# A change to a kernel

A Trainium2 kernel in Tile for eight cores. Each change is traced through the code before it is run; then its result is given, and at the end why.

## The inputs

From the reference program:

~~~python
D_MODEL = 1024
BATCH = 1
SEQ = 512
DEPTH = 1
N_BRANCH = 4
BRANCH_WIDTH = 512
EPS = 1e-6
Q_BLOCK = 128
GM_GROUPS = 4
GM_CHUNK = 128
GM_GROUP_DIM = BRANCH_WIDTH // GM_GROUPS
DSA_HEADS = 4
DSA_HEAD_DIM = BRANCH_WIDTH // DSA_HEADS
DSA_LATENT = 128
IDX_HEADS = 4
IDX_DIM = 64
TOPK_MAX = 256
CONV_WIDTH = 3
FOX_HEADS = 4
FOX_HEAD_DIM = BRANCH_WIDTH // FOX_HEADS
W = BRANCH_WIDTH
IN_SPLITS = (
    W, W, W,
    W, DSA_LATENT, IDX_HEADS * IDX_DIM, IDX_DIM, IDX_HEADS, W,
    W, W, W, W,
    W, W, W, FOX_HEADS, W,
    N_BRANCH * D_MODEL,
)
IN_WIDTH = sum(IN_SPLITS)
kernel_name = "hybrid_parallel_gated_mixers"
_drawn_inputs = setup_float32
def setup_float32(seed: int = 0) -> dict:
    key = jax.random.key(0)
    ks = jax.random.split(key, 16)
    f32 = jnp.float32
    nrm = lambda k, shp, sc: jax.random.normal(k, shp, f32) * sc
    return {
        'x': nrm(ks[0], (BATCH, SEQ, D_MODEL), 1.0),
        'norm_g': 1.0 + nrm(ks[1], (DEPTH, D_MODEL), 0.05),
        'w_in': nrm(ks[2], (DEPTH, D_MODEL, IN_WIDTH), D_MODEL ** -0.5),
        'gm_ln_g': 1.0 + nrm(ks[3], (DEPTH, W), 0.05),
        'gm_ln_b': nrm(ks[4], (DEPTH, W), 0.02),
        'gm_w_s': nrm(ks[5], (DEPTH, GM_GROUPS, GM_CHUNK, GM_CHUNK), GM_CHUNK ** -0.5),
        'gm_b_s': 1.0 + nrm(ks[6], (DEPTH, GM_GROUPS, GM_CHUNK), 0.1),
        'dsa_kv_g': 1.0 + nrm(ks[7], (DEPTH, DSA_LATENT), 0.05),
        'dsa_w_uk': nrm(ks[8], (DEPTH, DSA_HEADS, DSA_LATENT, DSA_HEAD_DIM), DSA_LATENT ** -0.5),
        'dsa_w_uv': nrm(ks[9], (DEPTH, DSA_HEADS, DSA_LATENT, DSA_HEAD_DIM), DSA_LATENT ** -0.5),
        'conv_w': nrm(ks[10], (DEPTH, CONV_WIDTH, W), CONV_WIDTH ** -0.5),
        'fox_b_f': jax.random.uniform(ks[11], (DEPTH, FOX_HEADS), f32, minval=1.0, maxval=4.0),
        'w_branch': nrm(ks[12], (DEPTH, N_BRANCH, W, D_MODEL), W ** -0.5),
        'w_out': nrm(ks[13], (DEPTH, D_MODEL, D_MODEL), 0.5 * D_MODEL ** -0.5),
        'final_g': 1.0 + nrm(ks[14], (D_MODEL,), 0.05),
    }
def setup_float32(seed=0):
    import zlib
    import numpy as np
    out = dict(_drawn_inputs(seed))
    spreads = {}
    factors = {'gm_ln_g': 8.0, 'gm_ln_b': 51.332, 'gm_b_s': 3.536, 'dsa_kv_g': 8.0, 'fox_b_f': 29.088}
    for name, (base, spread) in spreads.items():
        noise = np.random.default_rng([zlib.crc32(name.encode()), seed]).standard_normal(out[name].shape)
        drawn = base * np.exp(spread * noise) if base else spread * noise
        out[name] = __import__('jax').numpy.asarray(drawn.astype(out[name].dtype))
    for name, factor in factors.items():
        out[name] = (out[name] * factor).astype(out[name].dtype)
    return out
def setup_inputs():
    return {k: jnp.asarray(v).astype(jnp.bfloat16) for k, v in setup_float32(0).items()}
~~~

## The kernel

This version passes the check below. Parts that the changes do not touch are left out, as marked.

~~~python
from concourse import mybir
import concourse.bass as bass
import numpy as np
from concourse.libnrt import PhysicalAddress, get_dma_mask_from_physical, physical_to_logical_core_id
BF = mybir.dt.bfloat16
F32 = mybir.dt.float32
F32R = mybir.dt.float32r
I16 = mybir.dt.int16
AF = mybir.ActivationFunctionType
ALU = mybir.AluOpType
GROUPS = [list(range(8))]
BIG = 2.0 ** 100
SCALE = 128.0 ** -0.5
NB = 16
def input_shard_spec():
    g = ("core_b", "hbm")
    return {
        "x": (None, ("core_a", "core_b", "hbm"), None),
        "gm_w_s": (None, g, None, None),
        "gm_b_s": (None, g, None),
        "gm_ln_g": (None, g),
        "gm_ln_b": (None, g),
        "fox_b_f": (None, g),
    }
def _chip_cores(arm, node):
    cores = range(arm % 128 // 8 * 8, arm % 128 // 8 * 8 + 8)
    return {physical_to_logical_core_id(k, node) % 8: k for k in cores}
def _positions():
    i = np.arange(128)
    pos = np.zeros((8, 128, 3), np.float32)
    for r in range(8):
        pos[r, :, 0] = 64 * r + i % 64
        for qt in range(2):
            pos[r, :, 1 + qt] = 256 * qt + 64 * (i // 32) + 32 * (r // 4) + i % 32
    return pos
def kernel(tc, ins, outs):
# ... lines 37 to 39 left out
    win = ins["w_in"][0].rearrange("(k p) c -> p k c", p=128)
    v, s, t, g = nc.vector, nc.scalar, nc.tensor, nc.gpsimd
    E = mybir.EngineType
    with tc.sbuf_pool(name="sb", bufs=1) as pool, tc.psum_pool(name="ps", bufs=1) as pp, tc.manual_schedule(
        engines={E.PE, E.Activation, E.DVE, E.Pool, E.SP}
    ):
        def T(name, shape, dt=BF, tag=None, bufs=1):
            if tag is None:
                return pool.tile(shape, dt, name=name)
            return pool.tile(shape, dt, name=name, tag=tag, bufs=bufs)
        def F2(name, shape=(128, 512)):
            return T(name, list(shape), F32, "f2k", 8)
        def P(name, shape, dt, tag, bufs):
            return pp.tile(list(shape), dt, name=name, tag=tag, bufs=bufs)
        def pj(name, shape=(128, 512), dt=F32):
            return P(name, shape, dt, "pj", 3)
        def at(name, shape=(128, 512), dt=F32):
            return P(name, shape, dt, "at", 2)
        def sm(name, shape=(128, 512), dt=F32):
            return P(name, shape, dt, "sm", 1)
        def br(name, shape=(128, 512), dt=F32):
            return P(name, shape, dt, "br", 2)
        def gate(dst):
            g.memset(dst[(slice(0, 1),) * len(dst.shape)], 0.0)
        def load(dst, src):
            nc.sync.dma_start(out=dst, in_=src)
        x_hr = T("x_hr", [128, 512])
        load(x_hr[0:64, :], ins["x"][0][:, 0:512])
        nc.scalar.dma_start(out=x_hr[64:128, :], in_=ins["x"][0][:, 512:1024])
        warm = T("warm", [128, 512])
# ... lines 70 to 78 left out
        identb = T("identb", [128, 128])
# ... lines 80 to 89 left out
        pid = nc.sync.partition_id()
        h_i = pid % 4
# ... lines 92 to 95 left out
        load(pos[:], pos_d[bass.ds(pid, 1), :, :].rearrange("a p c -> (a p) c"))
        def wtile(name, n):
            return T(name, [128, 8, n])
        def wload(w, expr, n):
            load(w[:], win[:, :, bass.ds(expr, n)])
        w_dk = wtile("w_dk", 128)
# ... lines 102 to 112 left out
        cst = T("cst", [128, 8, 2, 66])
        g.memset(cst[:, 0, :, 0:2], 0.0)
        lsx = T("lsx", [128, 8], F32)
# ... lines 116 to 121 left out
        tri = trit[:]
# ... lines 123 to 128 left out
        zq_r = T("zq_r", [128, 8, 2, 64])
        c_r = T("c_r", [128, 8, 2, 66])
        g_r = T("g_r", [128, 8, 4, 64])
# ... lines 132 to 136 left out
        with tc.collective(replica_groups=GROUPS, shared_outs=shared, sems=10) as cc:
            def a2a(i, dst, src):
                cc.remote_dma_broadcast_einops(dst, src, remote_sem=cc.sems[i], rearrange="R p (S f) -> S p R f")
            def recv(i, tile):
                cc.wait_inc(cc.sems[i], 16, acquire=[tile[:]])
# ... lines 142 to 182 left out
            for hf in range(2):
                recv(hf, hall[hf])
            v.tensor_tensor(out=lo[:], in0=xg[:], in1=hi[:], op=ALU.subtract)
            w_dv = T("w_dv", [128, 8, 129])
            gate(w_dv[:])
            load(w_dv[:, :, 0:128], win[:, :, bass.ds(6084 + h_i * 128, 128)])
            load(w_dv[:, :, 128:129], win[:, :, bass.ds(6596 + h_i, 1)])
            def H(k):
                return hall[k // 4][:, k % 4].rearrange("p r f -> p (r f)")
            c_ps = br("c_ps", (64, 128))
            sp_p = at("sp_p", (64, 324))
            def mm_sp(x, o, c0, n, start, stop):
                for k in range(8):
                    t.matmul(o, lhsT=x[:, k, :], rhs=w_sp[k // 4][:, k % 4, c0:c0 + n], start=start and k == 0, stop=stop and k == 7)
            mm_sp(hi, c_ps[:], 0, 128, True, True)
            mm_sp(hi, sp_p[:, 256:324], 384, 68, True, False)
            mm_sp(lo, sp_p[:, 256:324], 384, 68, False, True)
            mm_sp(hi, sp_p[:, 0:256], 128, 256, True, False)
            mm_sp(lo, sp_p[:, 0:256], 128, 256, False, True)
            cj = T("cj", [64, 128])
            cs = T("cs", [64, 1], F32)
            s.activation(out=cj[:], in_=c_ps[:], func=AF.Square, scale=rstd[0:64, :], accum_out=cs[:])
            cms = T("cms", [64, 1], F32)
            g.tensor_scalar(out=cms[:], in0=cs[:], scalar1=1.0 / 128, scalar2=1e-6, op0=ALU.mult, op1=ALU.add)
            crs = T("crs", [64, 1], F32)
            g.tensor_tensor(out=crs[:], in0=cms[:], in1=mhalf[0:64, 0:1], op=ALU.pow)
            tin = T("tin", [64, 1280])
            kif = T("kif", [64, 64], F32)
            def q4(ap):
                return ap.rearrange("p (h f) -> p h f", h=4).unsqueeze(2).to_broadcast([64, 4, 2, 64])
            def q5(ap):
                return ap.rearrange("p (h d f) -> p h d f", h=4, d=2)
            cr2 = T("cr2", [64, 1], F32)
            v.tensor_tensor(out=cr2[:], in0=crs[:], in1=rstd[0:64, :], op=ALU.mult)
            v.scalar_tensor_tensor(out=tin[:, 0:128], in0=c_ps[:], scalar=cr2[:], in1=kvg[0:64, :], op0=ALU.mult, op1=ALU.mult)
            v.tensor_scalar(out=kif[:], in0=sp_p[:, 256:320], scalar1=rstd[0:64, :], scalar2=None, op0=ALU.mult)
            v.tensor_copy(out=tin[:, 128:192], in_=kif[:])
            v.tensor_tensor(out=tin[:, 192:256], in0=kif[:], in1=tin[:, 128:192], op=ALU.subtract)
            tt_p = sm("tt_p", (128, 10, 64), BF)
            for j in (0, 1):
                t.transpose(tt_p[:, j, :], tin[:, 128 * j:128 * j + 128], identb[0:64, 0:64])
            tsend = T("tsend", [128, 2, 64])
            v.tensor_copy(out=tsend[:], in_=tt_p[:, 0:2, :])
            cc.remote_dma_broadcast_einops(
                tall[:].rearrange("p x s -> p (x s)"), tsend[:].rearrange("p x f -> p (x f)"),
                remote_sem=cc.sems[2], repeat="R p (j f) -> S p (j R f)", sizes=dict(f=64))
            recv(2, tall)
            s.copy(out=q5(tin[:, 256:768]), in_=q4(sp_p[:, 0:256]))
            kd_p = pj("kd_p")
            def mm_kd(k0):
                for k in range(k0, k0 + 4):
                    t.matmul(kd_p[:], lhsT=w_dk[:, k, :], rhs=H(k), start=k == 0, stop=k == 7)
            mm_kd(0)
            kdT = T("kdT", [128, 512])
            w_av = wtile("w_av", 128)
            gate(w_av[:])
            wload(w_av, 512 + h_i * 128, 128)
            w_zq = wtile("w_zq", 256)
            wload(w_zq, 1024 + pid * 256 + p_i * 452 + ((pid // 2) % 2) * p_i * 3588, 256)
            w_dq = wtile("w_dq", 128)
            wload(w_dq, 5060 + h_i * 128, 128)
            bff = T("bff", [128, 1])
            load(bff[:], ins["fox_b_f"][0].partition_broadcast(128))
            w_au = wtile("w_au", 128)
            wload(w_au, h_i * 128, 128)
            w_g = [T("w_g%d" % i, [128, 8, 256]) for i in range(2)]
            for i in range(2):
                wload(w_g[i], 7112 + 256 * i + pid * 512, 256)
            gws = T("gws", [128, 128])
            load(gws[:], ins["gm_w_s"][0, 0])
            gbs = T("gbs", [1, 128])
            load(gbs[:], ins["gm_b_s"][0])
            lng = T("lng", [128, 128])
            load(lng[:], ins["gm_ln_g"][0].partition_broadcast(128))
            lnb = T("lnb", [128, 128])
            load(lnb[:], ins["gm_ln_b"][0].partition_broadcast(128))
            w_c = wtile("w_c", 256)
            wload(w_c, 3012 + pid * 256, 256)
            v.tensor_tensor(out=q5(tin[:, 768:1280]), in0=q4(sp_p[:, 0:256]), in1=q5(tin[:, 256:768]), op=ALU.subtract)
            for j in range(2, 10):
                t.transpose(tt_p[:, j, :], tin[:, 128 * j:128 * j + 128], identb[0:64, 0:64])
            qiT = T("qiT", [128, 8, 64])
            v.tensor_copy(out=qiT[:], in_=tt_p[:, 2:10, :])
            wsel = T("wsel", [128, 2], F32)
            for i in range(2):
                v.tensor_copy(out=wsel[64 * i:64 * i + 64, :], in_=sp_p[:, 320 + 2 * i:322 + 2 * i])
            wd = [T("wd%d" % i, [128, 128], F32) for i in range(2)]
            for i in range(2):
                v.tensor_scalar(out=wd[i][:], in0=i2, scalar1=wsel[:, i:i + 1], scalar2=None, op0=ALU.mult)
            c01 = T("c01", [128, 512])
            cneg = T("cneg", [128, 512])
            v.tensor_scalar(out=c01[:], in0=kidx[:], scalar1=pos[:, 0:1], scalar2=None, op0=ALU.is_le)
            v.tensor_scalar(out=cneg[:], in0=kidx[:], scalar1=pos[:, 0:1], scalar2=-32768.0, op0=ALU.is_gt, op1=ALU.mult)
            mm_kd(4)
            hp = T("hp", [128, 8, 8, 32])
            for i in range(2):
                v.tensor_copy(
                    out=hp[:, 4 * i:4 * i + 4],
                    in_=hall[i][:].rearrange("p k r (a f) -> p k r a f", a=2)[:, :, :, bass.ds(vp, 1), :].rearrange("p k r a f -> p k r (a f)"))
            def HP(k):
                return hp[:, k].rearrange("p r f -> p (r f)")
# ... lines 284 to 298 left out
            def mm_vd(kb):
                for k in range(8):
                    t.matmul(vd_p[kb // 2][:, kb % 2, :], lhsT=H(k)[:, 128 * kb:128 * kb + 128], rhs=w_dv[:, k, :], start=k == 0, stop=k == 7)
# ... lines 302 to 322 left out
            R = {}
            queues = {e: [] for e in ("PE", "ACT", "DVE", "POOL", "SP")}
            done = set()
            def op(eng, name, deps=()):
                def reg(fn):
                    queues[eng].append((name, tuple(deps), fn))
                    return fn
                return reg
            def flush():
                while any(queues.values()):
                    moved = False
                    for e in queues:
                        while queues[e] and all(d in done for d in queues[e][0][1]):
                            nm, _, fn = queues[e].pop(0)
                            fn()
                            done.add(nm)
                            moved = True
                    assert moved, {e: q[0][:2] for e, q in queues.items() if q}
# ... lines 341 to 347 left out
            ls, pre = lsx[:, 0:4], lsx[:, 4:8]
            wb = {n: T("wb%d" % n, [128, 4, 1024]) for n in range(4)}
            w_uk = T("w_uk", [128, 4, 128])
            w_uv = T("w_uv", [128, 4, 128])
            cw = T("cw", [128, 3, 4])
            cw12 = T("cw12", [12, 128])
            fg = T("fg", [128, 512])
            w_o = [T("w_o%d" % i, [128, 2, 1024]) for i in range(4)]
            wov = ins["w_out"][0].rearrange("(k p) c -> p k c", p=128)
            def wb_load(n):
                load(wb[n][:], ins["w_branch"][0, n].rearrange("(w p) d -> p w d", p=128))
            @op("SP", "ld1", ["gate1"])
            def _():
                load(w_uk[:], ins["dsa_w_uk"][0].rearrange("h l d -> l h d"))
                load(cw12[:], ins["conv_w"][0].rearrange("j (b p) -> (j b) p", p=128))
                wb_load(2)
            @op("SP", "ld2", ["gate2"])
            def _():
                wb_load(0)
                load(w_uv[:], ins["dsa_w_uv"][0].rearrange("h l d -> l h d"))
                wb_load(3)
            @op("SP", "ld3", ["gate3"])
            def _():
                wb_load(1)
            @op("SP", "ld3b", ["gate3b"])
            def _():
                for i in range(3):
                    load(w_o[i][:], wov[:, 2 * i:2 * i + 2, :])
            @op("SP", "ld4", ["gate4"])
            def _():
                for hf in range(2):
                    load(fg[64 * hf:64 * hf + 64, :], ins["final_g"][512 * hf:512 * hf + 512].partition_broadcast(64))
                load(w_o[3][:], wov[:, 6:8, :])
            def mm8(out_, lhs, rhs):
                for k in range(8):
                    t.matmul(out_, lhsT=lhs(k), rhs=rhs(k), start=k == 0, stop=k == 7)
            @op("PE", "va")
            def _():
                p = R["va"] = pj("va_p", (128, 4, 128))
                for c in range(4):
                    mm8(p[:, c, :], lambda k: H(k)[:, 128 * c:128 * c + 128], lambda k: w_av[:, k, :])
            def pe_proj(name, w, off):
                @op("PE", name)
                def _():
                    p = R[name] = pj(name + "_p")
                    mm8(p[:], lambda k: w[:, k, off:off + 128], H)
            def pe_half(name, w):
                @op("PE", name)
                def _():
                    p = R[name] = pj(name + "_p", (128, 256))
                    mm8(p[:], lambda k: w[:, k, :], HP)
# ... lines 399 to 403 left out
            def _():
                p = R["cum"] = sm("cum_p", (128, 4))
                t.matmul(p[:], lhsT=tri, rhs=ls, start=True, stop=False)
                t.matmul(p[:], lhsT=ones_f[:], rhs=pre, start=False, stop=True)
            pe_proj("g0", w_g[0], 0)
            @op("PE", "ck", ["cumb"])
            def _():
                p = R["ck"] = sm("ck_p")
                for kb in range(4):
                    t.matmul(p[:, 128 * kb:128 * kb + 128], lhsT=R["cumb"][:, kb, :], rhs=ident, start=True, stop=True)
            pe_proj("g1", w_g[0], 128)
            @op("PE", "ws", ["ld1"])
            def _():
                p = R["ws"] = br("wsT_p", (128, 128), BF)
                t.transpose(p[:], gws[:], identb[:])
                p = R["cwp"] = br("cw_p", (128, 12), BF)
                t.transpose(p[:], cw12[:], identb[0:12, 0:12])
            pe_proj("c0", w_c, 0)
            pe_proj("c1", w_c, 128)
            @op("PE", "lgd", ["qdT"])
            def _():
                R["lgd"] = []
                for qt in range(2):
                    nk = 256 * (qt + 1)
                    lg = (sm, br)[qt]("lgd%d" % qt, (128, nk))
                    t.matmul(lg[:], lhsT=R["qdT"][:, 128 * qt:128 * qt + 128], rhs=kdT[:, 0:nk], start=True, stop=True)
                    R["lgd"].append(lg)
            @op("PE", "uk", ["ld1"])
            def _():
                p = R["uk"] = pj("ukT_p", (128, 4, 128), BF)
                for i in range(4):
                    t.transpose(p[:, i, :], w_uk[:, i, :], identb[:])
            @op("PE", "cn")
            def _():
                p = R["cn"] = pj("cn_p", (128, 4, 128), BF)
                for i in range(4):
                    t.transpose(p[:, i, :], tall[:, 0, 128 * i:128 * i + 128], identb[:])
            pe_proj("g2", w_g[1], 0)
            @op("PE", "ql", ["ukT", "zq_send"])
            def _():
                p = R["ql"] = pj("ql_p", (128, 4, 64))
                for i in range(4):
                    t.matmul(p[:, i, :], lhsT=R["ukT"][:, i, :], rhs=zf[:, 4 + i, :], start=True, stop=True)
            @op("PE", "lgb", ["qlT"])
            def _():
                R["lgb"] = []
                for j in range(2):
                    lg = at("lgb%d" % j)
                    t.matmul(lg[:], lhsT=R["qlT"][:, 128 * j:128 * j + 128], rhs=tall[:, 0, :], start=True, stop=True)
                    R["lgb"].append(lg)
            pe_proj("g3", w_g[1], 128)
            def pe_pt(nm, nk):
                @op("PE", nm + "_pt", [nm + "_e", nm + "_dg"])
                def _():
                    p = R[nm + "_pt"] = pj(nm + "_pt", (128, nk // 128, 128))
                    for kb in range(nk // 128):
                        t.matmul(p[:, kb, :], lhsT=R[nm + "_e"][:, 128 * kb:128 * kb + 128], rhs=R[nm + "_dg"][:], start=True, stop=True)
            def pe_yd(qt):
                @op("PE", "yd%d" % qt, ["d%d_ptb" % qt])
                def _():
                    p = R["yd%d" % qt] = br("yd_p%d" % qt, (128, 128))
                    nb = 2 * (qt + 1)
                    for kb in range(nb):
                        t.matmul(p[:], lhsT=vd[:, kb, :], rhs=R["d%d_ptb" % qt][:, kb, :], start=kb == 0, stop=kb == nb - 1)
            def pe_ol(j):
                @op("PE", "ol%d" % j, ["b%d_ptb" % j])
                def _():
                    p = R["ol%d" % j] = at("ol_p%d" % j, (128, 128))
                    for kb in range(4):
                        t.matmul(p[:], lhsT=R["cnat"][:, kb, :], rhs=R["b%d_ptb" % j][:, kb, :], start=kb == 0, stop=kb == 3)
            def pe_branch(n, y):
                @op("PE", "br%d" % n, [y, "wb%d" % n])
                def _():
                    p = R["br%d" % n] = br("b_p%d" % n, (128, 8, 64))
                    for j in range(8):
                        for w in range(4):
                            t.matmul(p[:, j, :], lhsT=wb[n][:, w, 128 * j:128 * j + 128], rhs=R[y][:, w, :], start=w == 0, stop=w == 3)
# ... lines 481 to 487 left out
            def _():
                p = R["mix"] = br("mix_p", (128, 4, 64))
                t.matmul(p[:].rearrange("p c f -> p (c f)"), lhsT=ones_r[:], rhs=R["gbsp"][:].rearrange("p c r f -> p (c r f)"), start=True, stop=False)
                for c in range(4):
                    t.matmul(p[:, c, :], lhsT=R["vn"][:, c, :], rhs=R["wsTp"][:].rearrange("p r f -> p (r f)"), start=False, stop=c == 3)
# ... lines 493 to 495 left out
            def _():
                p = R["o"] = at("o_p", (128, 4, 64))
                for i in range(4):
                    t.matmul(p[:, i, :], lhsT=w_uv[:, i, :], rhs=R["ol"][:, 64 * i:64 * i + 64], start=True, stop=True)
# ... lines 500 to 504 left out
            def _():
                R["br1"] = [br("b_p1%d" % i, (128, 4, 64)) for i in range(2)]
                for j in range(8):
                    for w in range(4):
                        t.matmul(R["br1"][j // 4][:, j % 4, :], lhsT=wb[1][:, w, 128 * j:128 * j + 128], rhs=R["yb"][:, w, :], start=w == 0, stop=w == 3)
            def act_copy(name, dep, mk, src=None):
                @op("ACT", name, [dep])
                def _():
                    d = R[name] = mk()
                    s.copy(out=d[:], in_=(src or (lambda: R[dep][:]))())
            @op("ACT", "vas", ["va"])
            def _():
                s.copy(out=vas[:], in_=R["va"][:])
            @op("ACT", "fl", ["fa"])
            def _():
                fe = T("fe", [128, 4], F32)
                s.activation(out=fe[:], in_=R["fa"][:], func=AF.Exp)
                R["fl"] = T("fl", [128, 4], F32)
                s.activation(out=R["fl"][:], in_=fe[:], func=AF.Ln, bias=1.0)
            def act_z(b):
                @op("ACT", "zst%d" % b, ["z%d" % b])
                def _():
                    s.copy(out=zst[:, :, b, :], in_=R["z%d" % b][:].rearrange("p (r f) -> p r f", r=8))
            def act_g(b):
                @op("ACT", "gst%d" % b, ["g%d" % b])
                def _():
                    s.activation(out=gst[:, :, b, :], in_=R["g%d" % b][:].rearrange("p (r f) -> p r f", r=8), func=AF.Tanh, scale=0.5)
            def act_c(b):
                @op("ACT", "cst%d" % b, ["c%d" % b])
                def _():
                    cv = R["c%d" % b][:].rearrange("p (r f) -> p r f", r=8)
                    s.copy(out=cst[:, :, b, 2:66], in_=cv)
                    s.copy(out=cst[:, 1:8, b, 0:2], in_=cv[:, 0:7, 62:64])
# ... lines 538 to 544 left out
            def _():
                R["cks"] = F2("cks")
                s.mul(R["cks"][:], R["ck"][:], -1.0 / SCALE)
            act_g(1)
            @op("ACT", "vn0", ["nmr"])
            def _():
                R["vn0"] = F2("vn0", (128, 4, 128))
                for c in range(4):
                    s.activation(out=R["vn0"][:, c, :], in_=vas[:, c, :], func=AF.Identity, scale=R["ar"][:, c:c + 1], bias=R["nmr"][:, c:c + 1])
            act_c(0)
            @op("ACT", "zt", ["zq_send"])
            def _():
                z = R["zt"] = T("zt", [128, 16, 64])
                s.activation(out=z[:, 0:4, :], in_=zf[:, 0:4, :], func=AF.Tanh, scale=0.5)
                s.activation(out=z[:, 8:16, :], in_=zf[:, 8:16, :], func=AF.Tanh, scale=0.5)
# ... lines 560 to 562 left out
            def act_exp(nm, nk):
                @op("ACT", nm + "_e", [nm + "_lo"])
                def _():
                    e = R[nm + "_e"] = T(nm + "_e", [128, nk], BF, "ex", 3)
                    z = R[nm + "_z"] = T(nm + "_z", [128, 2], F32)
                    s.activation(out=e[:], in_=R[nm + "_lo"][:], func=AF.Exp, bias=R[nm + "_m"][:, 1:2], scale=SCALE, accum_out=z[:, 0:1])
# ... lines 569 to 573 left out
            def _():
                R["ct"] = T("ct", [128, 4, 64])
                s.activation(out=R["ct"][:], in_=cf[:, 12:16, 2:66], func=AF.Tanh, scale=0.5)
            def act_pt(nm, nk):
                act_copy(nm + "_ptb", nm + "_pt", lambda: T(nm + "_ptb", [128, nk // 128, 128]))
            def act_yd(qt):
                @op("ACT", "ydT%d" % qt, ["yd%d" % qt])
                def _():
                    if qt == 0:
                        R["ydT"] = T("ydT", [128, 256])
                    s.copy(out=R["ydT"][:, 128 * qt:128 * qt + 128], in_=R["yd%d" % qt][:])
            act_exp("b0", 512)
            act_exp("b1", 512)
            act_g(3)
            act_pt("d1", 512)
            act_pt("b0", 512)
            act_pt("b1", 512)
            act_yd(0)
            act_yd(1)
            @op("ACT", "ol", ["ol1"])
            def _():
                R["ol"] = T("ol", [128, 256])
                for j in range(2):
                    s.copy(out=R["ol"][:, 128 * j:128 * j + 128], in_=R["ol%d" % j][:])
            qj = T("qj", [128, 512], BF, tag="junk", bufs=1)
            cand = [T("cand%d" % n, [128, 1], F32) for n in range(NB)]
            sj = T("sj", [128, 18], F32)
            cur = [cand0]
            def topk(n):
                @op("DVE", "topk%d" % n)
                def _():
                    e = min(n + 3, 17)
                    v.tensor_scalar(out=qj[:], in0=qs[:], scalar1=cur[0][:], scalar2=None, op0=ALU.is_ge, op1=ALU.add, accum_out=cnts[:, 1 + n:2 + n])
                    v.scalar_tensor_tensor(out=sj[:, 0:e], in0=cnts[:, 0:e], scalar=128.0, in1=steps[:, 0:e], op0=ALU.is_ge, op1=ALU.mult, accum_out=cand[n][:])
                    cur[0] = cand[n]
# ... lines 609 to 611 left out
            def _():
                bffs = T("bffs", [128, 1], F32)
                v.tensor_copy(out=bffs[:], in_=bff[:])
                v.tensor_scalar(out=ff[:], in0=ff[:], scalar1=bffs[:], scalar2=None, op0=ALU.add)
                R["fa"] = T("fa", [128, 4], F32)
                v.scalar_tensor_tensor(out=R["fa"][:], in0=ff[:], scalar=-1.0, in1=ff[:], op0=ALU.mult, op1=ALU.min)
            topk(2)
            @op("DVE", "stats", ["vas"])
            def _():
                for c in range(4):
                    v.bn_stats(out=st[:, c, :], in_=vas[:, c, :])
# ... lines 623 to 625 left out
            def _():
                v.scalar_tensor_tensor(out=ls, in0=ff[:], scalar=0.0, in1=R["fl"][:], op0=ALU.min, op1=ALU.subtract)
                v.tensor_tensor_scan(out=pre[:, 1:4], data0=ls[:, 0:3], data1=ls[:, 0:3], initial=0.0, op0=ALU.add, op1=ALU.bypass)
# ... lines 629 to 632 left out
            def _():
                st4 = T("st4", [128, 4, 4, 6], F32)
                v.tensor_copy(out=st4[:].rearrange("p c r x -> p r c x"), in_=st_r[:, bass.ds(vp * 4, 4), :, :])
                mv = R["mv"] = T("mv", [128, 4, 2], F32)
                for c in range(4):
                    v.bn_aggr(out=mv[:, c, :], in_=st4[:, c, :, :].rearrange("p r x -> p (r x)"))
                R["av"] = T("av", [128, 4], F32)
                v.tensor_scalar(out=R["av"][:], in0=mv[:, :, 1], scalar1=1e-6, scalar2=None, op0=ALU.add)
# ... lines 641 to 644 left out
            def _():
                R["nmr"] = T("nmr", [128, 4], F32)
                v.scalar_tensor_tensor(out=R["nmr"][:], in0=R["mv"][:, :, 0], scalar=-1.0, in1=R["ar"][:], op0=ALU.mult, op1=ALU.mult)
            topk(11)
            topk(12)
            topk(13)
            topk(14)
            @op("DVE", "wsTp", ["ws"])
            def _():
                v.tensor_copy(out=cw[:].rearrange("p j b -> p (j b)"), in_=R["cwp"][:])
                wsT = T("wsT", [128, 128])
                v.tensor_tensor(out=wsT[:], in0=R["ws"][:], in1=tri, op=ALU.mult)
                R["wsTp"] = T("wsTp", [128, 2, 32])
                R["gbsp"] = T("gbsp", [1, 4, 2, 32])
                def part(src):
                    return src[:].rearrange("p (r a f) -> p r a f", r=2, a=2)[:, :, bass.ds(vp, 1), :].rearrange("p r a f -> p r (a f)")
                v.tensor_copy(out=R["gbsp"][:], in_=part(gbs).unsqueeze(1).to_broadcast([1, 4, 2, 32]))
                v.tensor_copy(out=R["wsTp"][:], in_=part(wsT))
            topk(15)
            eq = T("eq", [128, 512])
# ... lines 665 to 668 left out
            def _():
                thr = cur[0]
                v.tensor_scalar(out=eq[:], in0=qs[:], scalar1=thr[:], scalar2=-BIG, op0=ALU.is_equal, op1=ALU.mult)
                v.tensor_scalar(out=qj[:], in0=qs[:], scalar1=thr[:], scalar2=None, op0=ALU.is_gt, op1=ALU.add, accum_out=n1[:, 0:1])
                R["cumq"] = F2("cumq")
                v.tensor_tensor_scan(out=R["cumq"][:], data0=eq[:], data1=eq[:], initial=0.0, op0=ALU.add, op1=ALU.bypass)
                v.tensor_scalar(out=n1[:, 1:2], in0=n1[:, 0:1], scalar1=-128.0, scalar2=BIG, op0=ALU.add, op1=ALU.mult)
                v.tensor_scalar(out=lt[:], in0=qs[:], scalar1=thr[:], scalar2=-BIG, op0=ALU.is_lt, op1=ALU.mult)
                e2 = T("e2", [128, 512])
                v.scalar_tensor_tensor(out=e2[:], in0=R["cumq"][:], scalar=n1[:, 1:2], in1=eq[:], op0=ALU.is_lt, op1=ALU.mult)
                R["e2"] = e2
            def dve_lo(nm, lgk, idx, nk, bias):
                def fn():
                    lo_ = R[nm + "_lo"] = T(nm + "_lo", [128, nk], F32, "f2k", 8)
                    m = R[nm + "_m"] = T(nm + "_m", [128, 2], F32)
                    v.tensor_tensor_reduce(out=lo_[:], in0=R[lgk][idx][:], in1=bias(), scale=1.0, scalar=-3.0e38, op0=ALU.add, op1=ALU.max, accum_out=m[:, 0:1])
                    v.tensor_scalar(out=m[:, 1:2], in0=m[:, 0:1], scalar1=-SCALE, scalar2=None, op0=ALU.mult)
                return fn
# ... lines 687 to 689 left out
            def _():
                v.tensor_tensor(out=bb[:], in0=lt[:], in1=R["e2"][:], op=ALU.add)
            zs = T("zs", [128, 16, 64])
            @op("DVE", "zs", ["zt"])
            def _():
                zt = R["zt"]
                v.scalar_tensor_tensor(out=zs[:, 0:4, :], in0=zt[:, 0:4, :], scalar=1.0, in1=zf[:, 0:4, :], op0=ALU.add, op1=ALU.mult)
                v.scalar_tensor_tensor(out=zs[:, 8:16, :], in0=zt[:, 8:16, :], scalar=1.0, in1=zf[:, 8:16, :], op0=ALU.add, op1=ALU.mult)
            for j in range(2):
                op("DVE", "b%d_lo" % j, ["lgb"])(dve_lo("b%d" % j, "lgb", j, 512, lambda: bb[:]))
            def dve_dg(nm):
                @op("DVE", nm + "_dg", [nm + "_e"])
                def _():
                    z = R[nm + "_z"]
                    v.reciprocal(out=z[:, 1:2], in_=z[:, 0:1])
                    dg = R[nm + "_dg"] = T(nm + "_dg", [128, 128])
                    v.tensor_scalar(out=dg[:], in0=identb[:], scalar1=z[:, 1:2], scalar2=None, op0=ALU.mult)
            dve_dg("d0")
            @op("DVE", "d0_ptb", ["d0_pt"])
            def _():
                R["d0_ptb"] = T("d0_ptb", [128, 2, 128])
                v.tensor_copy(out=R["d0_ptb"][:], in_=R["d0_pt"][:])
            dve_dg("d1")
            dve_dg("b0")
            dve_dg("b1")
            @op("DVE", "yc", ["ct", "conv"])
            def _():
                czs = T("czs", [128, 4, 64])
                v.scalar_tensor_tensor(out=czs[:], in0=R["ct"][:], scalar=1.0, in1=cf[:, 12:16, 2:66], op0=ALU.add, op1=ALU.mult)
                v.tensor_tensor(out=czs[:], in0=czs[:], in1=cf[:, 0:4, 2:66], op=ALU.mult)
                R["yc"] = T("yc", [128, 4, 64])
                v.tensor_tensor(out=R["yc"][:], in0=czs[:], in1=R["conv"][:], op=ALU.mult)
            @op("DVE", "yaT", ["mix", "uaT"])
            def _():
                R["yaT"] = T("yaT", [128, 256])
                v.tensor_tensor(out=R["yaT"][:], in0=R["mix"][:].rearrange("p c f -> p (c f)"), in1=R["uaT"][:], op=ALU.mult)
            @op("DVE", "yb", ["o"])
            def _():
                R["yb"] = T("yb", [128, 4, 64])
                v.tensor_tensor(out=R["yb"][:], in0=R["o"][:], in1=zs[:, 8:12, :], op=ALU.mult)
            def dve_y(name, yr, z0, dep):
                @op("DVE", name, [dep])
                def _():
                    y = R[name] = T(name, [128, 4, 64])
                    v.tensor_tensor(
                        out=y[:].rearrange("q h (p f) -> q p h f", p=2), in0=yr[:].rearrange("q (p h) f -> q p h f", p=2),
                        in1=zs[:, z0:z0 + 4, :].rearrange("q h (p f) -> q p h f", p=2), op=ALU.mult)
            acc = [None]
            def dve_last():
                @op("DVE", "add1", ["br1", "g_send"])
                def _():
                    R["mT"] = []
                    for i in range(2):
                        o = F2("bl%d" % i, (128, 4, 64))
                        v.scalar_tensor_tensor(out=o[:], in0=gf[:, 1, 4 * i:4 * i + 4], scalar=1.0, in1=R["br1"][i][:], op0=ALU.add, op1=ALU.mult)
                        m = T("mT%d" % i, [128, 4, 64])
                        v.tensor_tensor(out=m[:], in0=acc[0][:, 4 * i:4 * i + 4], in1=o[:], op=ALU.add)
                        R["mT"].append(m)
            def dve_add(n, last=False):
                @op("DVE", "add%d" % n, ["br%d" % n, "g_send"])
                def _():
                    o = F2("bo%d" % n, (128, 8, 64))
                    v.scalar_tensor_tensor(out=o[:], in0=gf[:, n], scalar=1.0, in1=R["br%d" % n][:], op0=ALU.add, op1=ALU.mult)
                    if acc[0] is not None:
                        o2 = T("mT", [128, 8, 64]) if last else F2("ba%d" % n, (128, 8, 64))
                        v.tensor_tensor(out=o2[:], in0=acc[0][:], in1=o[:], op=ALU.add)
                        o = o2
                    acc[0] = o
            dve_y("ya", ya_r, 0, "ya_send")
            dve_y("yd", yd_r, 12, "yd_send")
            dve_add(2)
            dve_add(0)
            dve_add(3)
            dve_last()
            def send(name, i, tile, dst, src, dep, gated=None, a2=True):
                @op("POOL", name, dep)
                def _():
                    if a2:
                        a2a(i, dst, src())
                    else:
                        cc.remote_dma_broadcast_einops(dst, src(), remote_sem=cc.sems[i], repeat="R p f -> S p R f")
                    recv(i, tile)
                if gated:
                    @op("POOL", gated[0])
                    def _():
                        gate(gated[1][:])
            send("st_send", 6, st_r, st_r[:].rearrange("p r c x -> p r (c x)"), lambda: st[:].rearrange("p c x -> p (c x)"), ["stats"], ("gate1", w_uk), a2=False)
            send("zq_send", 3, zq_r, zq_r[:].rearrange("p r b f -> p r (b f)"), lambda: zst[:].rearrange("p s b f -> p (s b f)"), ["zst1"], ("gate2", wb[0]))
            @op("POOL", "ar", ["av"])
            def _():
                R["ar"] = T("ar", [128, 4], F32)
                g.tensor_tensor(out=R["ar"][:], in0=R["av"][:], in1=mhalf[:], op=ALU.pow)
            @op("POOL", "bd", ["cks"])
            def _():
                R["bd"] = []
                for qt in range(2):
                    b_ = F2("bd%d" % qt)
                    nk = 256 * (qt + 1)
                    g.tensor_tensor(out=b_[:, 0:nk], in0=R["cks"][:, 0:nk], in1=cmd[qt][:, 0:nk], op=ALU.add)
                    R["bd"].append(b_)
            @op("POOL", "gate3")
            def _():
                gate(wb[1][:])
            @op("POOL", "vn", ["vn0"])
            def _():
                R["vn"] = T("vn", [128, 4, 128])
                g.tensor_tensor(out=R["vn0"][:], in0=R["vn0"][:], in1=lng[:].unsqueeze(1).to_broadcast([128, 4, 128]), op=ALU.mult)
                g.tensor_tensor(out=R["vn"][:], in0=R["vn0"][:], in1=lnb[:].unsqueeze(1).to_broadcast([128, 4, 128]), op=ALU.add)
            send("c_send", 4, c_r, c_r[:].rearrange("p r b f -> p r (b f)"), lambda: cst[:].rearrange("p s b f -> p (s b f)"), ["cst1"], ("gate3b", w_o[0]))
            @op("POOL", "conv", ["wsTp"])
            def _():
                cy = T("cy", [128, 4, 66])
                g.tensor_tensor(out=cy[:], in0=cf[:, 4:8, :], in1=cf[:, 8:12, :], op=ALU.mult)
                ca = [T("ca%d" % j, [128, 4, 64], F32) for j in range(3)]
                for j in range(3):
                    g.tensor_tensor(out=ca[j][:], in0=cy[:, :, j:j + 64], in1=cw[:, j, :].unsqueeze(2).to_broadcast([128, 4, 64]), op=ALU.mult)
                g.tensor_tensor(out=ca[0][:], in0=ca[0][:], in1=ca[1][:], op=ALU.add)
                g.tensor_tensor(out=ca[0][:], in0=ca[0][:], in1=ca[2][:], op=ALU.add)
                R["conv"] = ca[0]
            send("g_send", 5, g_r, g_r[:].rearrange("p r b f -> p r (b f)"), lambda: gst[:].rearrange("p s b f -> p (s b f)"), ["gst3"])
            send("yd_send", 8, yd_r, yd_r[:], lambda: R["ydT"][:], ["ydT1"])
            send("ya_send", 7, ya_r, ya_r[:], lambda: R["yaT"][:], ["yaT"], ("gate4", fg))
            done.update(["wb%d" % n for n in range(4)])
            order = {
                "PE": "va z0 z1 qd ua cum g0 ck g1 ws uk cn lgd c0 ql lgb c1 g2 g3 d0_pt d1_pt b0_pt b1_pt yd0 yd1 mix ol0 ol1 br2 o br0 br3 br1",
                "ACT": "vas fl zst0 zst1 qdT uaT cumb gst0 cks gst1 ukT cnat vn0 d0_e cst0 qlT d1_e zt cst1 gst2 ct b0_e b1_e gst3 d1_ptb b0_ptb b1_ptb ydT0 ydT1 ol",
                "DVE": "topk0 topk1 fa topk2 stats topk3 topk4 lsx topk5 topk6 topk7 av topk8 topk9 topk10 nmr topk11 topk12 d0_lo topk13 wsTp d1_lo topk14 topk15 sel1 bb b0_lo b1_lo d0_dg d1_dg zs b0_dg b1_dg d0_ptb yc yaT yb ya yd add2 add0 add3 add1",
            }
            for e, names in order.items():
                by = {q[0]: q for q in queues[e]}
# ... lines 820 to 822 left out
            mT = R["mT"]
            f_o = [sm("f_o0", (128, 256)), br("f_o1", (128, 256))]
            for c in range(2):
                for k in range(8):
# ... lines 827 to 866 left out
~~~

## The check

Each version is built for the chip and then run in the instruction-level simulator with its race detector on. The run must end, and the outputs must be finite and agree with the reference within bounds. A version can fail by a data race, a semaphore race, a deadlock, NaN or inf, wrong values, a read of memory that it has not written, or a refusal by the build. The simulator fills memory that was never written with NaN and refuses most reads of bytes that still belong to an earlier tile. Tile gives a tile its slot at its first write; tiles of one tag take their slots in the order in which the code first writes them, while other ready work may be reordered; a deadlock over slots is found when the kernel is built. The race detector takes semaphore waits and drains, with what follows from them, as order. Queue order serves between TensorE's matmuls and transposes, except in the row-tile case below; on another engine it does not order a compute instruction's write after an earlier compute instruction's read, whatever the distance. It also counts as data races, when nothing orders them, two engines on one PSUM bank and 32-partition quadrant, reads included; two matmuls from different row tiles of one tiling mode into one bank and quadrant; and two Pool instructions in which different Q7 cores both read or both write the same 16 partitions, the cores being counted from each operand's start partition. A wait on an engine's compute instruction covers its earlier compute instructions. Most reads of SBUF or PSUM bytes last written under another tensor's name are refused, padding included.

## Change 1, to the kernel above

~~~diff
--- before.py
+++ after.py
@@ -183,22 +183,19 @@
             for hf in range(2):
                 recv(hf, hall[hf])
             v.tensor_tensor(out=lo[:], in0=xg[:], in1=hi[:], op=ALU.subtract)
-            w_dv = T("w_dv", [128, 8, 129])
-            gate(w_dv[:])
-            load(w_dv[:, :, 0:128], win[:, :, bass.ds(6084 + h_i * 128, 128)])
-            load(w_dv[:, :, 128:129], win[:, :, bass.ds(6596 + h_i, 1)])
             def H(k):
                 return hall[k // 4][:, k % 4].rearrange("p r f -> p (r f)")
             c_ps = br("c_ps", (64, 128))
-            sp_p = at("sp_p", (64, 324))
+            q_p = at("q_p", (64, 256))
+            ki_p = at("ki_p", (64, 68))
             def mm_sp(x, o, c0, n, start, stop):
                 for k in range(8):
                     t.matmul(o, lhsT=x[:, k, :], rhs=w_sp[k // 4][:, k % 4, c0:c0 + n], start=start and k == 0, stop=stop and k == 7)
             mm_sp(hi, c_ps[:], 0, 128, True, True)
-            mm_sp(hi, sp_p[:, 256:324], 384, 68, True, False)
-            mm_sp(lo, sp_p[:, 256:324], 384, 68, False, True)
-            mm_sp(hi, sp_p[:, 0:256], 128, 256, True, False)
-            mm_sp(lo, sp_p[:, 0:256], 128, 256, False, True)
+            mm_sp(hi, ki_p[:], 384, 68, True, False)
+            mm_sp(hi, q_p[:], 128, 256, True, False)
+            mm_sp(lo, ki_p[:], 384, 68, False, True)
+            mm_sp(lo, q_p[:], 128, 256, False, True)
             cj = T("cj", [64, 128])
             cs = T("cs", [64, 1], F32)
             s.activation(out=cj[:], in_=c_ps[:], func=AF.Square, scale=rstd[0:64, :], accum_out=cs[:])
@@ -215,7 +212,7 @@
             cr2 = T("cr2", [64, 1], F32)
             v.tensor_tensor(out=cr2[:], in0=crs[:], in1=rstd[0:64, :], op=ALU.mult)
             v.scalar_tensor_tensor(out=tin[:, 0:128], in0=c_ps[:], scalar=cr2[:], in1=kvg[0:64, :], op0=ALU.mult, op1=ALU.mult)
-            v.tensor_scalar(out=kif[:], in0=sp_p[:, 256:320], scalar1=rstd[0:64, :], scalar2=None, op0=ALU.mult)
+            v.tensor_scalar(out=kif[:], in0=ki_p[:, 0:64], scalar1=rstd[0:64, :], scalar2=None, op0=ALU.mult)
             v.tensor_copy(out=tin[:, 128:192], in_=kif[:])
             v.tensor_tensor(out=tin[:, 192:256], in0=kif[:], in1=tin[:, 128:192], op=ALU.subtract)
             tt_p = sm("tt_p", (128, 10, 64), BF)
@@ -227,15 +224,17 @@
                 tall[:].rearrange("p x s -> p (x s)"), tsend[:].rearrange("p x f -> p (x f)"),
                 remote_sem=cc.sems[2], repeat="R p (j f) -> S p (j R f)", sizes=dict(f=64))
             recv(2, tall)
-            s.copy(out=q5(tin[:, 256:768]), in_=q4(sp_p[:, 0:256]))
+            s.copy(out=q5(tin[:, 256:768]), in_=q4(q_p[:]))
             kd_p = pj("kd_p")
             def mm_kd(k0):
                 for k in range(k0, k0 + 4):
                     t.matmul(kd_p[:], lhsT=w_dk[:, k, :], rhs=H(k), start=k == 0, stop=k == 7)
-            mm_kd(0)
             kdT = T("kdT", [128, 512])
+            w_dv = T("w_dv", [128, 8, 129])
+            gate(w_dv[:])
+            load(w_dv[:, :, 0:128], win[:, :, bass.ds(6084 + h_i * 128, 128)])
+            load(w_dv[:, :, 128:129], win[:, :, bass.ds(6596 + h_i, 1)])
             w_av = wtile("w_av", 128)
-            gate(w_av[:])
             wload(w_av, 512 + h_i * 128, 128)
             w_zq = wtile("w_zq", 256)
             wload(w_zq, 1024 + pid * 256 + p_i * 452 + ((pid // 2) % 2) * p_i * 3588, 256)
@@ -243,11 +242,7 @@
             wload(w_dq, 5060 + h_i * 128, 128)
             bff = T("bff", [128, 1])
             load(bff[:], ins["fox_b_f"][0].partition_broadcast(128))
-            w_au = wtile("w_au", 128)
-            wload(w_au, h_i * 128, 128)
             w_g = [T("w_g%d" % i, [128, 8, 256]) for i in range(2)]
-            for i in range(2):
-                wload(w_g[i], 7112 + 256 * i + pid * 512, 256)
             gws = T("gws", [128, 128])
             load(gws[:], ins["gm_w_s"][0, 0])
             gbs = T("gbs", [1, 128])
@@ -257,15 +252,21 @@
             lnb = T("lnb", [128, 128])
             load(lnb[:], ins["gm_ln_b"][0].partition_broadcast(128))
             w_c = wtile("w_c", 256)
+            wload(w_g[0], 7112 + pid * 512, 256)
             wload(w_c, 3012 + pid * 256, 256)
-            v.tensor_tensor(out=q5(tin[:, 768:1280]), in0=q4(sp_p[:, 0:256]), in1=q5(tin[:, 256:768]), op=ALU.subtract)
+            wload(w_g[1], 7368 + pid * 512, 256)
+            w_au = wtile("w_au", 128)
+            wload(w_au, h_i * 128, 128)
+            v.tensor_tensor(out=q5(tin[:, 768:1280]), in0=q4(q_p[:]), in1=q5(tin[:, 256:768]), op=ALU.subtract)
             for j in range(2, 10):
                 t.transpose(tt_p[:, j, :], tin[:, 128 * j:128 * j + 128], identb[0:64, 0:64])
+            mm_kd(0)
+            mm_kd(4)
             qiT = T("qiT", [128, 8, 64])
             v.tensor_copy(out=qiT[:], in_=tt_p[:, 2:10, :])
             wsel = T("wsel", [128, 2], F32)
             for i in range(2):
-                v.tensor_copy(out=wsel[64 * i:64 * i + 64, :], in_=sp_p[:, 320 + 2 * i:322 + 2 * i])
+                v.tensor_copy(out=wsel[64 * i:64 * i + 64, :], in_=ki_p[:, 64 + 2 * i:66 + 2 * i])
             wd = [T("wd%d" % i, [128, 128], F32) for i in range(2)]
             for i in range(2):
                 v.tensor_scalar(out=wd[i][:], in0=i2, scalar1=wsel[:, i:i + 1], scalar2=None, op0=ALU.mult)
@@ -273,7 +274,6 @@
             cneg = T("cneg", [128, 512])
             v.tensor_scalar(out=c01[:], in0=kidx[:], scalar1=pos[:, 0:1], scalar2=None, op0=ALU.is_le)
             v.tensor_scalar(out=cneg[:], in0=kidx[:], scalar1=pos[:, 0:1], scalar2=-32768.0, op0=ALU.is_gt, op1=ALU.mult)
-            mm_kd(4)
             hp = T("hp", [128, 8, 8, 32])
             for i in range(2):
                 v.tensor_copy(
@@ -355,29 +355,29 @@
             w_o = [T("w_o%d" % i, [128, 2, 1024]) for i in range(4)]
             wov = ins["w_out"][0].rearrange("(k p) c -> p k c", p=128)
             def wb_load(n):
-                load(wb[n][:], ins["w_branch"][0, n].rearrange("(w p) d -> p w d", p=128))
+                for i in range(2):
+                    load(wb[n][:, 2 * i:2 * i + 2, :], ins["w_branch"][0, n].rearrange("(w p) d -> p w d", p=128)[:, 2 * i:2 * i + 2, :])
             @op("SP", "ld1", ["gate1"])
             def _():
                 load(w_uk[:], ins["dsa_w_uk"][0].rearrange("h l d -> l h d"))
                 load(cw12[:], ins["conv_w"][0].rearrange("j (b p) -> (j b) p", p=128))
+                wb_load(3)
+            @op("SP", "ld2", ["gate2"])
+            def _():
                 wb_load(2)
-            @op("SP", "ld2", ["gate2"])
-            def _():
+                load(w_uv[:], ins["dsa_w_uv"][0].rearrange("h l d -> l h d"))
                 wb_load(0)
-                load(w_uv[:], ins["dsa_w_uv"][0].rearrange("h l d -> l h d"))
-                wb_load(3)
             @op("SP", "ld3", ["gate3"])
             def _():
                 wb_load(1)
             @op("SP", "ld3b", ["gate3b"])
             def _():
-                for i in range(3):
+                for i in range(4):
                     load(w_o[i][:], wov[:, 2 * i:2 * i + 2, :])
             @op("SP", "ld4", ["gate4"])
             def _():
                 for hf in range(2):
                     load(fg[64 * hf:64 * hf + 64, :], ins["final_g"][512 * hf:512 * hf + 512].partition_broadcast(64))
-                load(w_o[3][:], wov[:, 6:8, :])
             def mm8(out_, lhs, rhs):
                 for k in range(8):
                     t.matmul(out_, lhsT=lhs(k), rhs=rhs(k), start=k == 0, stop=k == 7)
@@ -414,10 +414,9 @@
             pe_proj("g1", w_g[0], 128)
             @op("PE", "ws", ["ld1"])
             def _():
-                p = R["ws"] = br("wsT_p", (128, 128), BF)
-                t.transpose(p[:], gws[:], identb[:])
-                p = R["cwp"] = br("cw_p", (128, 12), BF)
-                t.transpose(p[:], cw12[:], identb[0:12, 0:12])
+                p = R["ws"] = br("wsT_p", (128, 140), BF)
+                t.transpose(p[:, 0:128], gws[:], identb[:])
+                t.transpose(p[:, 128:140], cw12[:], identb[0:12, 0:12])
             pe_proj("c0", w_c, 0)
             pe_proj("c1", w_c, 128)
             @op("PE", "lgd", ["qdT"])
@@ -587,7 +586,6 @@
             act_g(3)
             act_pt("d1", 512)
             act_pt("b0", 512)
-            act_pt("b1", 512)
             act_yd(0)
             act_yd(1)
             @op("ACT", "ol", ["ol1"])
@@ -651,9 +649,9 @@
             topk(14)
             @op("DVE", "wsTp", ["ws"])
             def _():
-                v.tensor_copy(out=cw[:].rearrange("p j b -> p (j b)"), in_=R["cwp"][:])
+                v.tensor_copy(out=cw[:].rearrange("p j b -> p (j b)"), in_=R["ws"][:, 128:140])
                 wsT = T("wsT", [128, 128])
-                v.tensor_tensor(out=wsT[:], in0=R["ws"][:], in1=tri, op=ALU.mult)
+                v.tensor_tensor(out=wsT[:], in0=R["ws"][:, 0:128], in1=tri, op=ALU.mult)
                 R["wsTp"] = T("wsTp", [128, 2, 32])
                 R["gbsp"] = T("gbsp", [1, 4, 2, 32])
                 def part(src):
@@ -712,6 +710,10 @@
             dve_dg("d1")
             dve_dg("b0")
             dve_dg("b1")
+            @op("DVE", "b1_ptb", ["b1_pt"])
+            def _():
+                R["b1_ptb"] = T("b1_ptb", [128, 4, 128])
+                v.tensor_copy(out=R["b1_ptb"][:], in_=R["b1_pt"][:])
             @op("DVE", "yc", ["ct", "conv"])
             def _():
                 czs = T("czs", [128, 4, 64])
@@ -757,9 +759,9 @@
                     acc[0] = o
             dve_y("ya", ya_r, 0, "ya_send")
             dve_y("yd", yd_r, 12, "yd_send")
+            dve_add(3)
             dve_add(2)
             dve_add(0)
-            dve_add(3)
             dve_last()
             def send(name, i, tile, dst, src, dep, gated=None, a2=True):
                 @op("POOL", name, dep)
@@ -774,7 +776,7 @@
                     def _():
                         gate(gated[1][:])
             send("st_send", 6, st_r, st_r[:].rearrange("p r c x -> p r (c x)"), lambda: st[:].rearrange("p c x -> p (c x)"), ["stats"], ("gate1", w_uk), a2=False)
-            send("zq_send", 3, zq_r, zq_r[:].rearrange("p r b f -> p r (b f)"), lambda: zst[:].rearrange("p s b f -> p (s b f)"), ["zst1"], ("gate2", wb[0]))
+            send("zq_send", 3, zq_r, zq_r[:].rearrange("p r b f -> p r (b f)"), lambda: zst[:].rearrange("p s b f -> p (s b f)"), ["zst1"], ("gate2", wb[2]))
             @op("POOL", "ar", ["av"])
             def _():
                 R["ar"] = T("ar", [128, 4], F32)
@@ -787,15 +789,12 @@
                     nk = 256 * (qt + 1)
                     g.tensor_tensor(out=b_[:, 0:nk], in0=R["cks"][:, 0:nk], in1=cmd[qt][:, 0:nk], op=ALU.add)
                     R["bd"].append(b_)
-            @op("POOL", "gate3")
-            def _():
-                gate(wb[1][:])
             @op("POOL", "vn", ["vn0"])
             def _():
                 R["vn"] = T("vn", [128, 4, 128])
                 g.tensor_tensor(out=R["vn0"][:], in0=R["vn0"][:], in1=lng[:].unsqueeze(1).to_broadcast([128, 4, 128]), op=ALU.mult)
                 g.tensor_tensor(out=R["vn"][:], in0=R["vn0"][:], in1=lnb[:].unsqueeze(1).to_broadcast([128, 4, 128]), op=ALU.add)
-            send("c_send", 4, c_r, c_r[:].rearrange("p r b f -> p r (b f)"), lambda: cst[:].rearrange("p s b f -> p (s b f)"), ["cst1"], ("gate3b", w_o[0]))
+            send("c_send", 4, c_r, c_r[:].rearrange("p r b f -> p r (b f)"), lambda: cst[:].rearrange("p s b f -> p (s b f)"), ["cst1"], ("gate3", wb[1]))
             @op("POOL", "conv", ["wsTp"])
             def _():
                 cy = T("cy", [128, 4, 66])
@@ -806,14 +805,15 @@
                 g.tensor_tensor(out=ca[0][:], in0=ca[0][:], in1=ca[1][:], op=ALU.add)
                 g.tensor_tensor(out=ca[0][:], in0=ca[0][:], in1=ca[2][:], op=ALU.add)
                 R["conv"] = ca[0]
-            send("g_send", 5, g_r, g_r[:].rearrange("p r b f -> p r (b f)"), lambda: gst[:].rearrange("p s b f -> p (s b f)"), ["gst3"])
+            send("g_send", 5, g_r, g_r[:].rearrange("p r b f -> p r (b f)"), lambda: gst[:].rearrange("p s b f -> p (s b f)"), ["gst3"], ("gate3b", w_o[0]))
             send("yd_send", 8, yd_r, yd_r[:], lambda: R["ydT"][:], ["ydT1"])
             send("ya_send", 7, ya_r, ya_r[:], lambda: R["yaT"][:], ["yaT"], ("gate4", fg))
             done.update(["wb%d" % n for n in range(4)])
             order = {
-                "PE": "va z0 z1 qd ua cum g0 ck g1 ws uk cn lgd c0 ql lgb c1 g2 g3 d0_pt d1_pt b0_pt b1_pt yd0 yd1 mix ol0 ol1 br2 o br0 br3 br1",
-                "ACT": "vas fl zst0 zst1 qdT uaT cumb gst0 cks gst1 ukT cnat vn0 d0_e cst0 qlT d1_e zt cst1 gst2 ct b0_e b1_e gst3 d1_ptb b0_ptb b1_ptb ydT0 ydT1 ol",
-                "DVE": "topk0 topk1 fa topk2 stats topk3 topk4 lsx topk5 topk6 topk7 av topk8 topk9 topk10 nmr topk11 topk12 d0_lo topk13 wsTp d1_lo topk14 topk15 sel1 bb b0_lo b1_lo d0_dg d1_dg zs b0_dg b1_dg d0_ptb yc yaT yb ya yd add2 add0 add3 add1",
+                "PE": "va z0 cum z1 ck qd lgd g0 c0 c1 d0_pt d1_pt uk ws cn ql lgb yd0 yd1 g1 g2 g3 ua b0_pt b1_pt mix ol0 ol1 br3 o br2 br0 br1",
+                "ACT": "fl vas zst0 cumb zst1 cks qdT gst0 cst0 cst1 d0_e d1_e ukT cnat qlT vn0 d1_ptb zt ydT0 ydT1 gst1 gst2 ct b0_e b1_e gst3 uaT b0_ptb ol",
+                "DVE": "topk0 fa topk1 topk2 lsx topk3 topk4 stats topk5 topk6 topk7 d0_lo topk8 d1_lo av topk9 d0_dg d1_dg topk10 nmr topk11 d0_ptb topk12 wsTp topk13 topk14 topk15 sel1 bb b0_lo b1_lo zs b0_dg b1_dg b1_ptb yd yc yaT add3 yb ya add2 add0 add1",
+                "POOL": "st_send gate1 bd zq_send gate2 ar c_send gate3 yd_send vn conv g_send gate3b ya_send gate4",
             }
             for e, names in order.items():
                 by = {q[0]: q for q in queues[e]}
~~~

### Trace

**Step 1, inventory.**
- `sp_p` (one `at` bank) becomes `q_p` and `ki_p` (both `at` banks); the hi/lo order is interleaved.
- The `w_dv` gate and loads move behind `recv(2, tall)`; `w_av` loses its gate; `w_au`, `w_g` and `w_c` loads are reordered on SP.
- `mm_kd(0)` moves behind the `tt_p` transposes, and `mm_kd(4)` up to directly after it.
- `wb_load` is split in two DMAs; wb[3] goes to ld1, wb[2] and wb[0] to ld2, all four `w_o` to ld3b.
- `ws` puts two transposes in one `br` tile instead of two.
- `b1_ptb` moves from ACT to DVE.
- Gates: gate2 on wb[2], gate3 after `c_send`, gate3b after `g_send`; new PE, ACT and DVE orders, and an explicit POOL order with `yd_send` before `g_send`.

**Step 2, `q_p`/`ki_p` accumulation.** Does interleaving open groups lose a partial sum? The order is hi into `ki_p`, hi into `q_p`, lo into `ki_p`, lo into `q_p`. `start=start and k == 0` clears once per group, on its hi pass. On trn2, the Trainium skill's PSUM page says, `first_mm` clears bits only in the one bank it writes. Each PSUM tile is padded to a bank, so `q_p`'s start cannot touch `ki_p`.

**Step 3, their columns and release.** Old 256:320 is now `ki_p[:, 0:64]`; old `320+2i` is now `64+2i`, ending at 68 for i=1. Weight column 384 with n=68 is unchanged. `q4(q_p[:])` covers 64×256. Both `at` slots are held until `kif`, `wsel`, the ACT copy and the DVE subtract, none of which needs a later `at` tile. Lines 142 to 182, 284 to 298 and 302 to 322, where other `at` tiles may live, are left out.

**Step 4, moved loads.** Who writes `w_dv` before its read? `gate(w_dv[:])` on Pool, then two SP loads; its printed reader is `mm_vd`, which stands later. SP blocking on that gate waits for Pool past `recv(2)`, which needs `tsend`, hence `w_sp`, not any load now behind the gate. `w_av`, `w_zq`, `w_c` and both `w_g` are still loaded before `flush`. Column `7368 = 7112 + 256` agrees with the old i=1. `mm_kd` 0 to 3 then 4 to 7 keeps start at 0 and stop at 7.

**Step 5, `ws` in one bank.** The tile is 140 bf16, 280 bytes. The second transpose starts at byte 256 with 12 columns, so every 2-byte pair fills an aligned word. One has K=128, the other K=12: different row tiles? The fault concerns row tiles of one tiling mode; a full-array transpose is another mode than a small one. The printed `mix` mixes a K=1 `ones_r` matmul with K=128 matmuls in one bank in the checked version. `wsTp` reads `[:, 128:140]` and `[:, 0:128]`, matching the writes, and no printed line still uses `cwp`.

**Step 6, order lists complete?** PE has 33 names before and after. ACT lacks only `b1_ptb`, which DVE gains. POOL's 15 names are all its registered ops; the old `gate3` op is gone and its name comes from `c_send`, so no name is doubled.

**Step 7, dependency run.**
- PE va, z0; DVE topk0, fa; ACT fl, vas, zst0; DVE topk1, topk2, lsx; PE cum; ACT cumb; PE z1, ck; ACT zst1, cks; PE qd; ACT qdT; PE lgd, g0, c0, c1.
- DVE stats; POOL st_send, gate1, bd, zq_send; DVE d0_lo, d1_lo, av; ACT gst0, cst0, cst1, d0_e, d1_e; DVE d0_dg, d1_dg; PE d0_pt, d1_pt, uk, ws, cn.
- POOL ar, c_send, gate3; DVE nmr, d0_ptb, wsTp; ACT ukT, cnat; PE ql; ACT qlT, vn0, d1_ptb; PE lgb, yd0, yd1; ACT ydT0, ydT1; POOL yd_send, vn, conv.
- PE g1, g2, g3, ua; DVE sel1, bb, b0_lo, b1_lo; ACT b0_e, b1_e, gst3, uaT; then g_send, b0_pt, b1_pt, mix, ol0, ol1, br3, o, and the adds.

No cycle appears on the printed dependencies. Some decorators (lsx, av, mix, o and others) are left out.

**Step 8, `pj` slots (3).** Writes run va, z0, z1, qd, g0, c0, c1, d0_pt, d1_pt, uk, cn, ql, g1, and so on. When `ql` needs a slot, `d1_pt` is still live: its reader `d1_ptb` follows `qlT` on ACT. Is that a slot deadlock? Under strict rotation `ql` would take `d1_pt`'s slot and close a cycle. Slots come from a free pool, however: `uk` is released by ukT, `d0_pt` by `d0_ptb`, neither of which needs `ql`, so one serves cn and another ql. Any free slot suffices; this is the tightest place.

After that, `d1_ptb` needs only vn0, hence nmr, hence ar. g1, g2, g3, ua, b0_pt and b1_pt are released by gst1, gst2, gst3, uaT, b0_ptb and DVE `b1_ptb`, in matching order.

**Step 9, other tags.**
- `sm` (1): cum freed by cumb, ck by cks, lgd0 by d0_lo; each precedes the next writer's need.
- `br` (2): lgd1 by d1_lo, ws by wsTp, yd0/yd1 by ydT0/ydT1, mix by yaT, br3 by add3, br2 by add2, br0 by add0. DVE's `yc yaT add3 yb ya add2 add0` does not wait on a later `br` tile.
- `at`: lgb freed by b0_lo and b1_lo, ol0/ol1 by `ol`, then o.
- `f2k` (8): cks, bd0, bd1, d0_lo, d1_lo, vn0 and cumq have independent releases. Earlier users are partly left out; the count did not grow.

**Step 10, weights.** The "wb" names are marked done, so emission must put loads before the branch matmuls. br3 needs `yd_send`, long after ld1. br0 and br2 follow ld2, whose gate2 precedes ar. br1 follows br0, which needs `ya_send`, after gate3; SP emits ld3 in the same pass. `w_o[3]` is loaded in ld3b, before the final matmuls. The half of wb not touched by a gate has no earlier writer.

**Step 11, collectives and `acc`.** Semaphore indices stay distinct: 6, 3, 4, 8, 5, 7. Every core runs the same order. `yd_send` waits for ydT1 everywhere, which needs no g_send or ya_send. add3 now comes first with `acc[0]` None, then add2 and add0; `dve_last` slices a [128, 8, 64] tile as before. Rounding of the sum changes only in order.

**Step 12, `b1_ptb` on DVE.** DVE reads fp32 PSUM and writes bf16 SBUF, which is legal. It precedes `yd` and waits for b1_pt, whose `b1_dg` stands just ahead.

**Step 13, weighing.** No certain fault was found. The riskiest new access is `ql`'s `pj` tile while `d1_pt` stays live; the ACT reads `ukT` and the DVE `d0_ptb` close it by freeing other slots. The remaining doubt is slot handling and the unprinted dependencies. The forecast is a pass, with a build-time deadlock as the next most likely result.

Verdict before the run: it passes the check (chance of passing: 70 in 100).

### Result

The version passed the check.

## Why change 1 passed

A near version deadlocked:

~~~text
concourse.bass_interp.DeadlockException: Deadlock detected!
Tile lgd1_606 (needed by I-607, InstMatmult from kernel.py::429) is waiting for a slot of tag 'br' of pool 'ps' (bufs=2); all of that tag's slots are held by cw_p_586, wsT_p_584.
If the tiles on a line above must be live at the same time, raise bufs= for their tag or give some of them another tag.
Core 0, ins I-609, InstMatmult from kernel.py::383 deadlocked waiting for instruction I-607, InstMatmult from kernel.py::429 to start in instruction I-609
Core 0, ins I-610, InstMatmult from kernel.py::383 deadlocked waiting for instruction I-609, InstMatmult from kernel.py::383 to start in instruction I-610
[cut]
~~~

From that version to this one (the hunks that bear on the fault; 5 others are left out):

~~~diff
--- before.py
+++ after.py
@@ -415,8 +415,7 @@
             @op("PE", "ws", ["ld1"])
             def _():
-                p = R["ws"] = br("wsT_p", (128, 128), BF)
-                t.transpose(p[:], gws[:], identb[:])
-                p = R["cwp"] = br("cw_p", (128, 12), BF)
-                t.transpose(p[:], cw12[:], identb[0:12, 0:12])
+                p = R["ws"] = br("wsT_p", (128, 140), BF)
+                t.transpose(p[:, 0:128], gws[:], identb[:])
+                t.transpose(p[:, 128:140], cw12[:], identb[0:12, 0:12])
             pe_proj("c0", w_c, 0)
             pe_proj("c1", w_c, 128)
@@ -651,7 +650,7 @@
             @op("DVE", "wsTp", ["ws"])
             def _():
-                v.tensor_copy(out=cw[:].rearrange("p j b -> p (j b)"), in_=R["cwp"][:])
+                v.tensor_copy(out=cw[:].rearrange("p j b -> p (j b)"), in_=R["ws"][:, 128:140])
                 wsT = T("wsT", [128, 128])
-                v.tensor_tensor(out=wsT[:], in0=R["ws"][:], in1=tri, op=ALU.mult)
+                v.tensor_tensor(out=wsT[:], in0=R["ws"][:, 0:128], in1=tri, op=ALU.mult)
                 R["wsTp"] = T("wsTp", [128, 2, 32])
                 R["gbsp"] = T("gbsp", [1, 4, 2, 32])
@@ -812,7 +811,7 @@
             done.update(["wb%d" % n for n in range(4)])
             order = {
-                "PE": "va z0 cum z1 ck qd ws lgd g0 c0 c1 d0_pt d1_pt uk cn ql lgb yd0 yd1 g1 g2 g3 ua b0_pt b1_pt mix ol0 ol1 br3 o br2 br0 br1",
+                "PE": "va z0 cum z1 ck qd lgd g0 c0 c1 d0_pt d1_pt uk ws cn ql lgb yd0 yd1 g1 g2 g3 ua b0_pt b1_pt mix ol0 ol1 br3 o br2 br0 br1",
                 "ACT": "fl vas zst0 cumb zst1 cks qdT gst0 cst0 cst1 d0_e d1_e ukT cnat qlT vn0 d1_ptb zt ydT0 ydT1 gst1 gst2 ct b0_e b1_e gst3 uaT b0_ptb ol",
-                "DVE": "topk0 fa topk1 topk2 lsx topk3 topk4 stats topk5 topk6 topk7 d0_lo topk8 d1_lo av topk9 d0_dg d1_dg topk10 nmr topk11 d0_ptb topk12 topk13 wsTp topk14 topk15 sel1 bb b0_lo b1_lo zs b0_dg b1_dg b1_ptb yd yc yaT add3 yb ya add2 add0 add1",
+                "DVE": "topk0 fa topk1 topk2 lsx topk3 topk4 stats topk5 topk6 topk7 d0_lo topk8 d1_lo av topk9 d0_dg d1_dg topk10 nmr topk11 d0_ptb topk12 wsTp topk13 topk14 topk15 sel1 bb b0_lo b1_lo zs b0_dg b1_dg b1_ptb yd yc yaT add3 yb ya add2 add0 add1",
                 "POOL": "st_send gate1 bd zq_send gate2 ar c_send gate3 yd_send vn conv g_send gate3b ya_send gate4",
             }
~~~

The place that could break is tag `br`, two slots, around `lgd`. `lgd1` takes a `br` slot; `d1_lo` reads it and stands ahead of `wsTp` on DVE, and `wsTp` releases the `ws` tile.

The near version has `ck qd ws lgd` on PE. Its `ws` opened two `br` tiles, `wsT_p` and `cw_p`, which the message names as holding every slot while `lgd1_606` waits (I-607). Their only printed reader is `wsTp`, which follows `d1_lo`, and that needs `lgd1`: a cycle. I-609 and I-610 queue behind it.

Here PE reads `ck qd lgd g0 c0 c1 d0_pt d1_pt uk ws`, so `lgd1` gets its slot first, and `br("wsT_p", (128, 140), BF)` takes one slot instead of two. By the slot count either edit alone would break this cycle (not run). Moving `wsTp` ahead of `topk13` leaves it behind `d1_lo`, so it does not bear on it.

The kernel before the change also had `ws` ahead of `lgd` with two tiles. There DVE's `d0_lo topk13 wsTp d1_lo` protected it: of the `lgd` tiles `d0_lo` reads only `lgd0`, which is in `sm`, so `wsTp` could run before `lgd1` had its slot.

The rule, that a tile waits while its tag's slots are all held, comes from the message and the code.

On a chip. No chip run of this version is shown, and a pass in the simulator leaves that open.

The trace in hindsight. The forecast was right. Step 9 decided it by pairing `br` tiles with their releasers, but it did not say why `lgd1` must not find both slots held by `ws`; the order of `lgd` ahead of `ws`, which the near version reverses, stands in step 7's run.

Step 4 is false in "waits for Pool past `recv(2)`": `cc.wait_inc` executes nothing by default and holds no engine; later accesses to `tall` wait, and the gate writes `w_dv`.

Recounted and sound: 33 PE names, 15 POOL names, 280 bytes in `ws`, and the six semaphore indices.

Step 8's doubt about `ql` is settled by the pass: `d0_pt` and `uk` free their `pj` slots without it. Steps 3, 7 and 9 rested partly on left-out lines; step 10 did so for the branch inputs.

To carry over. When an engine order is rewritten, take each PSUM tag with few slots: list its tiles in PE order, and check that no tile waiting for a slot is needed by instructions queued ahead of all the readers that would free one.
